# A change to a kernel

A Trainium2 kernel in raw Bass. Each change is traced through the code before it is run; then its result is given, and at the end why.

## The inputs

From the reference program:

~~~python
D_MODEL = 1024
BATCH = 1
SEQ = 256
DEPTH = 1
N_META = 16
SSD_EXPAND = 2
D_INNER = SSD_EXPAND * D_MODEL
SSD_HEADDIM = 64
SSD_HEADS = D_INNER // SSD_HEADDIM
SSD_GROUPS = 4
SSD_HPG = SSD_HEADS // SSD_GROUPS
D_STATE = 128
CONV_K = 4
CONV_DIM = D_INNER + 2 * SSD_GROUPS * D_STATE
CHUNK = 256
DT_MIN = 1e-3
DT_MAX = 1e-1
MLA_HEADS = 16
QK_NOPE = 64
QK_ROPE = 32
V_HEAD = 64
Q_LORA = 384
KV_LORA = 256
ROPE_THETA = 10000.0
Q_BLOCK = 128
N_EXPERTS = 32
TOP_K = 4
D_EXPERT = D_MODEL
SWIGLU_ALPHA = 1.702
SWIGLU_LIMIT = 7.0
MOE_BLOCK = 256
EPS = 1e-5
MLA_EPS = 1e-6
IN_SPLITS = [
    D_INNER,
    D_INNER + CONV_DIM,
    D_INNER + CONV_DIM + SSD_HEADS,
    D_INNER + CONV_DIM + SSD_HEADS + Q_LORA,
    D_INNER + CONV_DIM + SSD_HEADS + Q_LORA + KV_LORA + QK_ROPE,
]
IN_COLS = IN_SPLITS[-1] + 2 * D_MODEL
kernel_name = "meta_ssd_mla_gated_moe_block"
~~~

The reference program's inputs, by name, type and shape:

~~~text
x: float32 [1, 256, 1024]
meta_tokens: float32 [16, 1024]
norm_mix: float32 [1, 1024]
w_in: float32 [1, 1024, 7872]
conv_w: float32 [1, 4, 3072]
conv_b: float32 [1, 3072]
dt_bias: float32 [1, 32]
a_log: float32 [1, 32]
d_skip: float32 [1, 32]
ssd_norm: float32 [1, 2048]
w_ssd_out: float32 [1, 2048, 1024]
q_norm: float32 [1, 384]
w_uq: float32 [1, 384, 1536]
kv_norm: float32 [1, 256]
w_ukv: float32 [1, 256, 2048]
w_o: float32 [1, 1024, 1024]
w_out: float32 [1, 1024, 1024]
norm_ffn: float32 [1, 1024]
w_router: float32 [1, 1024, 32]
b_router: float32 [1, 32]
w_mlp1: float32 [1, 32, 1024, 2048]
b_mlp1: float32 [1, 32, 2048]
w_mlp2: float32 [1, 32, 1024, 1024]
b_mlp2: float32 [1, 32, 1024]
norm_final: float32 [1024]
~~~

## The kernel

This version passes the check below. Parts that the changes do not touch are left out, as marked.

~~~python
import concourse.bass as bass
from concourse import mybir
from contextlib import ExitStack
F32 = mybir.dt.float32
F32R = mybir.dt.float32r
I32 = mybir.dt.int32
ALU = mybir.AluOpType
ACT = mybir.ActivationFunctionType
AX = mybir.AxisListType
P = 128
D = 1024
KD = D // P
# ... lines 13 to 27 left out
E = 32
# ... lines 29 to 51 left out
NSLOT, SLOT = 6, 4096
PIECE = KD * P
NSPLIT = 3
UNIT = 4096
W1_UNITS, W2_UNITS = 4, 2
E_UNITS = W1_UNITS + W2_UNITS
# ... lines 58 to 60 left out
EXTRA_AT = [0, 11264]
# ... lines 62 to 70 left out
def meta_ssd_mla_moe(nc, x, meta, slabs, vecs, rows, wts, b1, b2, out):
    ctx = ExitStack()
    with ctx:
# ... lines 74 to 105 left out
        def v(name, i=0, n=None):
            a, b = VEC[name]
            return vec[:, a + i:(b if n is None else a + i + n)]
# ... lines 109 to 171 left out
        actT = w(4096, 512).rearrange("p (j t) -> p j t", j=4)
# ... lines 173 to 178 left out
        actT_last = xgT
# ... lines 180 to 219 left out
        w1_in = [sem(f"w1_in{i}") for i in range(W1_UNITS)]
        w1_odd_in = [sem(f"w1_odd_in{i}") for i in range(W1_UNITS)]
        w2_in = [sem(f"w2_in{i}") for i in range(W2_UNITS)]
        extra_in = [sem(f"extra_in{i}") for i in range(len(EXTRA_AT))]
        up_used, down_used = sem("up_used"), sem("down_used")
# ... lines 225 to 260 left out
        down_done, ob_ready, scattered = sem("down_done"), sem("ob_ready"), sem("scattered")
# ... lines 262 to 288 left out
        w1_sb = [ring[:, s * SLOT:s * SLOT + UNIT] for s in W1_SLOT]
        w1_odd = [w(at, UNIT) for at in ODD_AT]
        w2_sb = [ring[:, s * SLOT:s * SLOT + UNIT] for s in W2_SLOT]
        extra = [w(at, UNIT // 2) for at in EXTRA_AT]
# ... lines 293 to 301 left out
        def _(sp):
# ... lines 303 to 305 left out
            sp.dma_start(xtok[:, 1, :], x[P - NMETA:2 * P - NMETA, :]).then_inc(x_in[1], 16)
            sp.dma_start(xtok[0:TAIL, 2, :], x[2 * P - NMETA:SEQ, :]).then_inc(x_in[2], 16)
            def unit_of(e, u):
                return wts[bass.ds((e * E_UNITS + u) * P, P), :]
            def load_w1(e, u, odd):
                buf, arrival = (w1_odd, w1_odd_in) if odd else (w1_sb, w1_in)
                sp.dma_start(buf[u], unit_of(e, u)).then_inc(arrival[u], 16)
            def load_w2(e, c):
                sp.dma_start(w2_sb[c], unit_of(e, W1_UNITS + c)).then_inc(w2_in[c], 16)
            def load_extra(i):
                half = unit_of(1, W1_UNITS)[:, i * (UNIT // 2):(i + 1) * (UNIT // 2)]
                sp.dma_start(extra[i], half).then_inc(extra_in[i], 16)
            for i, (name, n) in enumerate(SLABS):
                s = SLOT_OF[name]
                turn = NEIGHBOURS[s].index(name)
                if turn:
                    sp.wait_ge(*used[NEIGHBOURS[s][turn - 1]])
                sp.dma_start(slab(name), slabs[:, OFF[i]:OFF[i] + n]).then_inc(slab_in[s], 16)
                if name == "g0":
                    load_w1(1, 0, True)
                elif name == "so2":
                    sp.wait_ge(proj_done, len(UNITS))
                    for i in range(2):
                        sp.dma_start(b1all[i * E:(i + 1) * E, :].rearrange("e (j c) -> e j c", j=2),
                                     b1.rearrange("e (j i c) -> e j i c", j=2, i=2)[:, :, i, :]).then_inc(bias_in, 16)
                    for n in range(2):
                        sp.dma_start(b2all[SLOTS + n * E:SLOTS + (n + 1) * E, :], b2[:, n * 512:(n + 1) * 512]).then_inc(bias_in, 16)
                    load_w1(0, 0, False)
                    load_extra(0)
                elif name == "so3":
                    sp.wait_ge(yn_ready, NX)
                    sp.dma_start(xres[:, 0, :], x[0:P, :]).then_inc(xres_in, 16)
                    sp.dma_start(xres[:, 1, :], x[P:2 * P, :]).then_inc(xres_in, 16)
                    for n in range(2):
                        sp.dma_start(nfin[n], rows[:, D + n * 512:D + (n + 1) * 512]).then_inc(rows_in, 16)
            TURN = 11
            def load_up(e, t, odd):
                for u in range(W1_UNITS):
                    if u < W1_UNITS - 1:
                        sp.wait_ge(up_used, (t - 2) * (W1_UNITS - 1) + u + 1)
                    else:
                        sp.wait_ge(up_done, t - 1)
                    load_w1(e, u, odd)
            def load_down(e, t):
                sp.wait_ge(down_used, t)
                load_w2(e, 0)
                sp.wait_ge(down_done, t)
                load_w2(e, 1)
            sp.wait_ge(*used["so3"])
            load_w1(0, 3, False)
            sp.wait_ge(out_done, 2 * KD)
            load_w1(0, 1, False)
            load_w1(0, 2, False)
            sp.wait_ge(merged, 2 * KD)
            sp.dma_start(nf, rows[:, 0:D]).then_inc(rows_in, 16)
            load_w1(1, 1, True)
            load_w1(1, 2, True)
            load_extra(1)
            sp.wait_ge(*used["wout0"])
            load_w2(0, 0)
            sp.wait_ge(*used["wout1"])
            load_w2(0, 1)
            sp.wait_ge(xn_ready, 4)
            sp.wait_ge(h1_squared, 4)
            sp.wait_ge(h1_kept, 1)
            load_w1(1, 3, True)
            load_up(2, 2, 0)
            load_up(3, 3, 1)
            sp.wait_ge(down_done, 1)
            load_w2(1, 1)
            load_w2(2, 0)
            load_up(4, 4, 0)
            sp.wait_ge(down_done, 2)
            load_w2(2, 1)
            with sp.Fori(1, TURN) as i:
                for odd in (0, 1):
                    e = 2 * i + odd
                    load_up(e + 3, e + 3, 1 - odd)
                    load_down(e + 1, e + 1)
            for e in range(2 * TURN, E - 3):
# ... lines 386 to 395 stand in the diff
                    load_down(0, r * E)
                    with sp.Fori(0, E // 2 - 1) as i:
                        for odd in (0, 1):
                            e = 2 * i + odd
                            load_up(e + 2, r * E + e + 2, odd)
                            load_down(e + 1, r * E + e + 1)
                    load_down(E - 1, r * E + E - 1)
            for n in range(2):
                sp.wait_ge(y1_ready, n + 1)
                sp.dma_start(out[P:2 * P, n * 512:(n + 1) * 512], fin[:, 1, n * 512:(n + 1) * 512]).then_inc(y_out, 16)
            sp.wait_ge(y_out, 64)
        @block.gpsimd
        def _(pool):
            steps = 0
            def link(ins):
                nonlocal steps
                steps += 1
                ins.then_inc(pool_step, 1)
                pool.wait_ge(pool_step, steps)
            link(pool.memset(shifted[:, :], 0.0))
            pool.affine_select(out=shifted[:, :], in_=shifted[:, :], pattern=[[-1, 2 * P]], compare_op=ALU.not_equal, fill=1.0,
                               base=P - NMETA, channel_multiplier=1).then_inc(consts_ready, 1)
            pool.memset(sm(0, 16), 0.0)
            pool.memset(As[:, :], 0.0)
            pool.memset(mid[:, 2, :], 0.0).then_inc(meta_zero, 1)
            pool.memset(xraw[:, :, 0:3], 0.0).then_inc(zeros_ready, 1)
            pool.wait_ge(consts_ready, 1)
            pool.tensor_tensor(ident2[:, :], ident[:, 0:E + 1], ident[:, E:2 * E + 1], ALU.add)
            link(pool.memset(ones[:, :], 1.0))
            link(pool.memset(tri[:, :], 1.0))
            link(pool.affine_select(out=tri[:, 0:P], in_=tri[:, 0:P], pattern=[[1, P]], compare_op=ALU.is_ge, fill=0.0,
                                    base=0, channel_multiplier=-1))
            link(pool.memset(keymask[:, :], 0.0))
            link(pool.affine_select(out=keymask[:, L - P:L], in_=keymask[:, L - P:L], pattern=[[-1, P]],
                                    compare_op=ALU.is_ge, fill=NEG, base=0, channel_multiplier=1))
            pool.iota(iota_slot1[:, :], pattern=[[1, SLOTS]], base=1, channel_multiplier=0,
                      allow_small_or_imprecise_dtypes=True)
            pool.iota(iota_slot[:, :], pattern=[[1, SLOTS]], base=0, channel_multiplier=0,
                      allow_small_or_imprecise_dtypes=True).then_inc(consts_ready, 1)
            for c in range(NX):
                pool.wait_ge(proj_read, U["z", c] + 1)
                link(pool.tensor_scalar(ztanh[:, c % 2, :], ztanh[:, c % 2, :], 1.0, None, ALU.add))
                if c:
                    pool.wait_ge(y2_ready, c)
                pool.tensor_tensor(zw, ztanh[:, c % 2, :], zcopy[:, c % 2, :], ALU.mult).then_inc(zw_ready, 1)
            pool.wait_ge(diff_ready, NX)
            pool.wait_ge(diff2_ready, NX)
            pool.memset(PW[:, :, :], -1.0).then_inc(moe_zero, 1)
            for c in range(NX):
                pool.wait_ge(y2_hi_ready, c + 1)
                pool.tensor_tensor(y2_lo[:, c, :], y2T[:, c, :], y2_hi[c], ALU.subtract).then_inc(y2_lo_ready, 1)
            pool.wait_ge(merged, 2 * KD)
            pool.memset(wpad[:, :, :], 0.0).then_inc(moe_zero, 1)
            pool.wait_ge(rows_in, 48)
            for b in range(2):
                for n in range(2):
                    half = slice(n * 512, (n + 1) * 512)
                    pool.wait_ge(h1_ready, 2 * b + n + 1)
                    pool.tensor_tensor(xn[:, b, half], h1[:, b, half], nf[:, half], ALU.mult).then_inc(xn_ready, 1)
            pool.wait_ge(h2_copied, 1)
            pool.tensor_tensor(fin[:, 0, 512:D], h2_copy, nfin[1][:, :], ALU.mult).then_inc(h2_scaled, 1)
        @block.scalar
        def _(a):
            a.wait_ge(meta_zero, 1)
            for b in ORDER:
                n = BLOCKS[b][1]
                a.wait_ge(x_in[b], 16 if b else 32)
                a.activation(junk[0:n, b, :], xtok[0:n, b, :], ACT.Square, accum_out=ssx[0:n, b:b + 1]).then_inc(x_squared, 1)
            def unit(kind, i):
                u = U[kind, i]
                a.wait_ge(proj_done, u + 1)
                return bank[u % 2]
            def hn_hi_of(i):
                a.wait_ge(hnN_ready, i + 1)
                a.activation(hn_hi[:, 4 * i:4 * i + 4, :], hnN[:, 4 * i:4 * i + 4, :], ACT.Copy).then_inc(hn_hi_ready, 1)
            def hi_of(p):
                a.wait_ge(*arrived(PIECES[p][0]))
                if p >= NSPLIT:
                    a.wait_ge(*PIECES[p - NSPLIT][2])
                a.activation(split[p % NSPLIT][:, 0], piece(p), ACT.Copy).then_inc(hi_ready, 1)
# ... lines 476 to 661 left out
            def expert_round(r):
# ... lines 663 to 666 left out
                def actT_of(t, actT=actT):
                    a.wait_ge(act_trans, t + 1)
                    a.activation(actT[:, :, :].rearrange("p j t -> p (j t)"), bank[7][:, :], ACT.Copy,
                                 scale=0.5).then_inc(actT_ready, 1)
                def ob_of(t, at=6):
                    a.wait_ge(down_done, t + 1)
                    a.activation(ob[:, :], bank[at][:, :], ACT.Copy).then_inc(ob_ready, 1)
                def step(t, gathers, routing):
# ... lines 675 to 682 left out
                    if not gathers:
                        actT_of(t + 1, actT_last)
                    ob_of(t)
                if r is FIRST:
# ... lines 687 to 696 left out
                step(t0, True, r is FIRST)
# ... lines 698 to 700 left out
                if r is FIRST:
# ... lines 702 to 705 left out
            FIRST = 0
            cm = []
            expert_round(FIRST)
# ... lines 709 to 728 left out
        def _(d):
# ... lines 730 to 743 left out
            def rsqrt(y, val, tmp, done=None):
# ... lines 745 to 750 left out
                if done is None:
# ... lines 752 to 1001 left out
            for u in range(PSO - PG):
# ... lines 1003 to 1006 left out
                chunks = [] if g is None else range(CHUNKS_PER_GROUP * g, CHUNKS_PER_GROUP * (g + 1))
                if stage is not None:
# ... lines 1009 to 1013 left out
                elif stage == 1:
                    newton(rs, val, tmp)
                    newton(rs, val, tmp)
                elif stage == 2:
# ... lines 1018 to 1100 left out
            def expert_round(r, first):
# ... lines 1102 to 1112 left out
                def pick(e, link, gathers):
                    again(hot_ready, t0 + e)
                    link(d.tensor_copy(pw[:, :], PW[:, 0:2, bass.ds(e, 1)].rearrange("p i o -> p (i o)")))
                    if gathers is not None:
# ... lines 1117 to 1154 left out
                n0 = 0 if first else (r - 1) * PER_ROUND + FIRST_ROUND + 1
                at = n0 + (1 if first else 2)
                if first:
# ... lines 1158 to 1202 left out
        def _(pe):
# ... lines 1204 to 1442 left out
            def wout_unit(b, n, ks):
                for k in ks:
                    if (b, n) == (0, 0) and k >= KD - 2:
                        pe.wait_ge(merged, KD + k + 1)
                    elif (b, n, k) == (0, 0, 0):
# ... lines 1448 to 1469 left out
            wout_unit(1, 1, range(0, 3))
            logits(0, 0)
            logits(0, 1)
            h1_transposes(1, 0)
            wout_unit(1, 1, range(3, KD)).then_inc(wout_done, 1)
            logits(1, 0)
            h1_transposes(1, 1)
            def keep_h1(b, n):
                return mm(bank[2 * b + n][:, :], ident[:, :], h1[:, b, n * 512:(n + 1) * 512], True, False)
            keep_h1(0, 0)
            logits(1, 1)
            keep_h1(0, 1)
            keep_h1(1, 0)
            pe.wait_ge(mask_ready, 1)
            mm(bank[6][:, 0:E], tri[:, 0:P], mask[:, 0, :])
            mm(bank[6][:, E:2 * E], ones[:, :], mask[:, 0, :], True, False)
            pe.wait_ge(mask_ready, 2)
            mm(bank[6][:, E:2 * E], tri[:, 0:P], mask[:, 1, :], False, True).then_inc(pos_done, 1)
            keep_h1(1, 1).then_inc(h1_kept, 1)
            def weights_trans():
                pe.wait_ge(route_ready, 1)
                pe.wait_ge(actT_ready, 1)
                for b in range(2):
                    last = pe.transpose(bank[7][:, b * P:(b + 1) * P], wpad[:, b, :], ident[:, :])
                last.then_inc(w_trans, 1)
            def down_bias():
                pe.wait_ge(wT_ready, 1)
                pe.wait_ge(bias_in, 64)
                for b in range(2):
                    for n in range(2):
                        rows = slice(SLOTS + n * E, SLOTS + (n + 1) * E)
                        mm(bank[2 * b + n][:, :], wTs[rows, b * P:(b + 1) * P], b2all[rows, :], False, False)
            def gather(t):
                pe.wait_ge(hot_ready, t + 1)
                for b in range(2):
                    for j in range(2):
                        last = mm(bank[7][j * SLOTS:(j + 1) * SLOTS, :], hot[:, b, :], xn[:, b, j * 512:(j + 1) * 512], b == 0, b == 1)
                last.then_inc(gather_done, 1)
            def gather_first():
                pe.wait_ge(hot_ready, 1)
                for half, done in ((0, low_gathered), (1, gather_done)):
                    for j in range(4):
                        k = 4 * half + j
                        for b in range(2):
                            last = mm(bank[7 - half][:, j * SLOTS:(j + 1) * SLOTS], xn[:, b, k * P:(k + 1) * P], hot[:, b, :], b == 0, b == 1)
                    last.then_inc(done, 1)
            def counts():
                mm(bank[6][:, SEQ:SEQ + E], ones[:, :], mask[:, 0, :], True, False)
                mm(bank[6][:, SEQ:SEQ + E], ones[:, :], mask[:, 1, :], False, True).then_inc(pos_done, 1)
            def gather_trans(t):
                pe.wait_ge(xg_ready, t)
                for j in range(4):
                    last = pe.transpose(bank[7][:, j * P:(j + 1) * P], xg[:, j * P:(j + 1) * P], ident[:, :])
                last.then_inc(xg_trans, 1)
            def act_transposes(t):
                pe.wait_ge(act_ready, t + 1)
                for j in range(4):
                    last = pe.transpose(bank[7][:, j * P:(j + 1) * P], act[:, j * P:(j + 1) * P], ident[:, :])
                last.then_inc(act_trans, 1)
            def scatter(t):
                pe.wait_ge(ob_ready, t + 1)
                pe.wait_ge(scat_ready, t + 1)
                for b in range(2):
                    for n in range(2):
                        rows = slice(n * SLOTS, (n + 1) * SLOTS)
                        mm(bank[2 * b + n][:, :], scat[rows, b * P:(b + 1) * P], ob[rows, :], False, False)
            def scatter_last(t):
                pe.wait_ge(ob_ready, t + 1)
                for b in range(2):
                    for n in range(2):
                        rows = slice(n * SLOTS, (n + 1) * SLOTS)
                        mm(bank[2 * b + n][:, :], scat_last[rows, b * P:(b + 1) * P], ob[rows, :], False, True).then_inc(scattered, 1)
            def hot_transposes(t, to=6):
                pe.wait_ge(hotw_ready, t + 1)
                for b in range(2):
                    last = pe.transpose(bank[to][:, b * P:(b + 1) * P], hotw[:, b, :, :].rearrange("p i s -> p (i s)"), ident[:, :])
                last.then_inc(scat_trans, 1)
            def up_bias(t, start=True):
                pe.wait_ge(bsel_ready, t + 1)
                for j in range(2):
# ... lines 1550 to 1556 stand in the diff
                    pe.wait_ge(xgT_ready, t + 1)
                weights, arrival = (w1_odd, w1_odd_in) if odd else (w1_sb, w1_in)
                for k in range(KD):
                    if first and k == 4:
# ... lines 1561 to 1567 stand in the diff
                            last = mm(bank[4 + i][j * SLOTS:(j + 1) * SLOTS, :],
                                      xgT[:, k % 4, (k // 4) * SLOTS:(k // 4 + 1) * SLOTS],
                                      weights[k // 2][:, at:at + 512], first and k == 0, k == KD - 1)
# ... lines 1571 to 1592 stand in the diff
                                  halves[k // 2][:, at:at + 512], k == 0, k == KD - 1)
                    if k == 3:
                        last.then_inc(down_used, 1)
                last.then_inc(down_done, 1)
            def expert_round(r):
                t0, pair0 = r * E, r * (E // 2)
                def step(t, pair, odd, gathers, scatters, routing, first=None):
                    def between(k):
                        if k == 2:
                            act_transposes(t)
                        elif k == 4:
                            if scatters:
                                scatter(t - 1)
                            hot_transposes(t)
                            if routing:
                                weights_trans()
                        elif k == 6 and gathers:
                            pe.wait_ge(actT_ready, t + 1)
                            if routing:
                                pe.wait_ge(wT_ready, 1)
# ... lines 1613 to 1628 stand in the diff
                    if r is FIRST and k == 2:
                        pe.wait_ge(bias_in, 64)
                        up_bias(t0, False)
                    if k == 6:
                        gather(t0 + 1)
                def last_transposes(t):
                    act_transposes(t)
                    pe.wait_ge(up_read, t + 1)
                    hot_transposes(t, 5)
                if r is FIRST:
                    gather_first()
                else:
                    gather(t0)
                    pe.wait_ge(ob_ready, t0)
                    pe.wait_ge(up_read, t0)
# ... lines 1644 to 1650 stand in the diff
                    step(1, 1, 0, True, True, False, first=1)
                    step(2, 1, 1, True, True, False)
                else:
                    step(t0, pair0, 1, True, False, False)
                with pe.Fori(1 if r is FIRST else 0, E // 2 - 2) as i:
                    step(t0 + 2 * i + 1, pair0 + i + 1, 0, True, True, False)
                    step(t0 + 2 * i + 2, pair0 + i + 1, 1, True, True, False)
                step(t0 + E - 3, pair0 + E // 2 - 1, 0, True, True, False)
                step(t0 + E - 2, pair0 + E // 2 - 1, 1, False, True, False)
                if r is FIRST:
# ... lines 1661 to 1667 stand in the diff
            pe.wait_ge(xn_ready, 4)
            cm = []
            expert_round(FIRST)
            with pe.If(cm[0] > SLOTS):
                with pe.Fori(1, SEQ // SLOTS) as r:
                    expert_round(r)
def pack_slabs(inp):
    import numpy as np
    w_in, w_ukv = inp["w_in"][0], inp["w_ukv"][0].reshape(KVL, MH, NOPE + VH)
    def rows(a):
        return a.reshape(-1, P, a.shape[1]).transpose(1, 0, 2).reshape(P, -1)
    parts = {"dkv": np.concatenate([w_in[:, DT0:DT0 + HEADS_S], w_in[:, KV0:KV0 + KVL + ROPE]], axis=1),
             "qa": w_in[:, QA0:QA0 + QL], "B": w_in[:, B0:B0 + 512], "C": w_in[:, C0:C0 + 512],
             "ukv": np.concatenate([w_ukv[:, :, :NOPE].reshape(KVL, -1), w_ukv[:, :, NOPE:].reshape(KVL, -1)], axis=1)}
    uq = inp["w_uq"][0].reshape(QL, MH // 2, 2, QH)
    uq = np.concatenate([uq[:, :, 0], uq[:, :, 1, NOPE:], uq[:, :, 1, :NOPE]], axis=2).reshape(QL, -1)
    for i in range(2):
        parts[f"uq{i}"] = uq[:, 768 * i:768 * (i + 1)]
        parts[f"wo{i}"] = inp["w_o"][0][:, 512 * i:512 * (i + 1)]
        parts[f"wout{i}"] = inp["w_out"][0][:, 512 * i:512 * (i + 1)]
    for i in range(4):
        parts[f"xs{i}"] = w_in[:, XS0 + 512 * i:XS0 + 512 * (i + 1)]
        parts[f"z{i}"] = w_in[:, Z0 + 512 * i:Z0 + 512 * (i + 1)]
        parts[f"g{i}"] = w_in[:, G0 + 512 * i:G0 + 512 * (i + 1)]
        parts[f"so{i}"] = inp["w_ssd_out"][0][:, 256 * i:256 * (i + 1)]
    return np.concatenate([rows(parts[name]) for name, _ in SLABS], axis=1)
def pack_experts(inp):
    import numpy as np
    up = inp["w_mlp1"][0].reshape(E, W1_UNITS, 2, P, 2, 512, 2).transpose(0, 1, 3, 2, 4, 6, 5).reshape(E, W1_UNITS, P, UNIT)
    down = inp["w_mlp2"][0].reshape(E, W2_UNITS, 4, P, D).transpose(0, 1, 3, 2, 4).reshape(E, W2_UNITS, P, UNIT)
    return np.concatenate([up, down], axis=1).reshape(E * E_UNITS * P, UNIT)
def pack_vectors(inp):
    import numpy as np
    def cols(a):
        return a.reshape(-1, P).T
    pos = np.arange(L, dtype=np.float32)
    inv = np.float32(10000.0) ** (-np.arange(0, ROPE, 2, dtype=np.float32) / np.float32(ROPE))
    ang = np.concatenate([pos[:, None] * inv[None, :], np.zeros((NB * P - L, 16), np.float32)])
    angq = ang[NMETA:L].reshape(2, P, 16).transpose(1, 0, 2).reshape(P, -1)
    blocks = {
        "norm_mix": cols(inp["norm_mix"][0]), "norm_ffn": cols(inp["norm_ffn"][0]),
        "conv_w": np.roll(inp["conv_w"][0].reshape(4, 24, P), 8, axis=1).transpose(2, 1, 0).reshape(P, -1),
        "conv_b": np.roll(cols(inp["conv_b"][0]), 8, axis=1), "ssd_norm": cols(inp["ssd_norm"][0]),
        "d_skip": cols(np.repeat(inp["d_skip"][0], 64)), "q_norm": cols(inp["q_norm"][0]),
        "kv_norm": cols(inp["kv_norm"][0]),
        "cos": np.cos(ang).reshape(NB, P, 16).transpose(1, 0, 2).reshape(P, -1),
        "sin": np.sin(ang).reshape(NB, P, 16).transpose(1, 0, 2).reshape(P, -1),
        "cosq": np.cos(angq), "sinq": np.sin(angq),
        "w_router": inp["w_router"][0].reshape(KD, P, E).transpose(1, 0, 2).reshape(P, -1),
    }
    for name in ("dt_bias", "a_log", "b_router"):
        blocks[name] = np.broadcast_to(inp[name][0][None, :], (P, E))
    return np.concatenate([blocks[name] for name in VEC], axis=1).astype(np.float32)
def kernel(**inputs):
    import numpy as np
    import concourse.bacc as bacc
    from concourse.bass_utils import run_bass_kernel_spmd
    inp = {k: np.asarray(a) for k, a in inputs.items()}
    arrays = {
        "x": inp["x"][0], "meta": inp["meta_tokens"], "slabs": pack_slabs(inp), "vecs": pack_vectors(inp),
        "rows": np.broadcast_to(np.concatenate([inp["norm_ffn"][0], inp["norm_final"]])[None, :], (P, 2 * D)),
        "wts": pack_experts(inp), "b1": inp["b_mlp1"][0].reshape(E, 2, 512, 2).transpose(0, 1, 3, 2).reshape(E, 2 * DE),
        "b2": inp["b_mlp2"][0],
    }
    arrays = {f"{k}_dram": np.ascontiguousarray(a) for k, a in arrays.items()}
    nc = bacc.Bacc("TRN2", target_bir_lowering=False, num_devices=1, dynamic_dma_scratch_size=1024)
    args = [nc.dram_tensor(k, a.shape, mybir.dt.from_np(a.dtype), kind="ExternalInput").ap() for k, a in arrays.items()]
    out = nc.dram_tensor("out_dram", (SEQ, D), F32, kind="ExternalOutput").ap()
    meta_ssd_mla_moe(nc, *args, out)
    r = run_bass_kernel_spmd(nc, [arrays], core_ids=[0])
    return r.results[0]["out_dram"].reshape(1, SEQ, D)
~~~

## The check

Each version is built for the chip and then run in the instruction-level simulator with its race detector on. The run must end, and the outputs must be finite and agree with the reference within bounds. A version can fail by a data race, a semaphore race, a deadlock, NaN or inf, wrong values, a read of memory that it has not written, or a refusal by the build. The simulator fills memory that was never written with NaN and refuses most reads of bytes that still belong to an earlier tile.

## Change 1, to the kernel above

~~~diff
--- before.py
+++ after.py
@@ -386,10 +386,15 @@
                 load_down(e + 1, e + 1)
                 load_up(e + 3, e + 3, (e + 1) % 2)
             load_down(E - 2, E - 2)
-            load_down(E - 1, E - 1)
+            sp.wait_ge(up_used, (E - 2) * (W1_UNITS - 1) + 1)
+            sp.dma_start(w1_sb[0], unit_of(E - 1, W1_UNITS)).then_inc(w1_in[0], 16)
+            sp.wait_ge(up_used, (E - 2) * (W1_UNITS - 1) + 2)
+            for at, n, arrival in ((0, 2048, w1_in[1]), (2048, 1024, extra_in[0]), (3072, 1024, extra_in[1])):
+                sp.dma_start(w1_sb[1][:, at:at + n], unit_of(E - 1, W1_UNITS + 1)[:, at:at + n]).then_inc(arrival, 16)
             sp.wait_ge(count_ready, 1)
             cm = sp.value_load(cmax_i[0:1, 0:1], min_val=0, max_val=SEQ)
             with sp.If(cm > SLOTS):
+                sp.wait_ge(down_done, E)
                 with sp.Fori(1, SEQ // SLOTS) as r:
                     load_up(0, r * E, 0)
                     load_up(1, r * E + 1, 1)
@@ -1550,7 +1555,7 @@
                     for i in range(2):
                         mm(bank[4 + i][j * SLOTS:(j + 1) * SLOTS, :], bsel[i * E:(i + 1) * E, :],
                            b1all[i * E:(i + 1) * E, j * 512:(j + 1) * 512], start, False)
-            def up(t, pair, odd, between, first=False):
+            def up(t, pair, odd, between, first=False, later=False):
                 if first:
                     pe.wait_ge(xgT_low_ready, 1)
                 else:
@@ -1561,7 +1566,8 @@
                         pe.wait_ge(xgT_ready, 1)
                     between(k)
                     if k % 2 == 0:
-                        pe.wait_ge(arrival[k // 2], 16 * (pair + 1))
+                        extra_use = 1 if later and not odd and k < 4 else 0
+                        pe.wait_ge(arrival[k // 2], 16 * (pair + 1 + extra_use))
                     for i in range(2):
                         for j in range(2):
                             at = k % 2 * 2048 + j * 1024 + i * 512
@@ -1571,22 +1577,28 @@
                     if k % 2 and k < KD - 1:
                         last.then_inc(up_used, 1)
                 last.then_inc(up_done, 1)
-            def down(t, to=6, actT=actT, between=None, first=None):
+            def down(t, to=6, actT=actT, between=None, first=None, later=False, final=False):
                 halves = [w2_sb[0][:, 0:UNIT // 2], w2_sb[0][:, UNIT // 2:UNIT], w2_sb[1][:, 0:UNIT // 2], w2_sb[1][:, UNIT // 2:UNIT]]
                 if first == 1:
                     halves[0:2] = extra
+                if final:
+                    halves = [w1_sb[0][:, 0:UNIT // 2], w1_sb[0][:, UNIT // 2:UNIT], w1_sb[1][:, 0:UNIT // 2], w1_sb[1][:, UNIT // 2:UNIT]]
                 pe.wait_ge(actT_ready, t + 1)
                 if between is None:
                     pe.wait_ge(scat_ready, t + 1)
                 for k in range(KD):
                     if between is not None and k == (2 if to == 4 else 4):
                         between()
-                    if k == 4:
-                        pe.wait_ge(w2_in[1], 16 * (t + 1))
+                    if final and k in (0, 4):
+                        pe.wait_ge(w1_in[k // 4], 16 * (E // 2 + 1))
+                    elif final and k >= 6:
+                        pe.wait_ge(extra_in[k - 6], 32)
+                    elif k == 4:
+                        pe.wait_ge(w2_in[1], 16 * t if later else 16 * (t + 1))
                     elif first == 1 and k in (0, 2):
                         pe.wait_ge(extra_in[k // 2], 16)
                     elif k == 0:
-                        pe.wait_ge(w2_in[0], 16 if first == 0 else 16 * t)
+                        pe.wait_ge(w2_in[0], 16 if first == 0 else 16 * (t - 1) if later else 16 * t)
                     for j in range(2):
                         at = k % 2 * 1024 + j * 512
                         last = mm(bank[to][j * SLOTS:(j + 1) * SLOTS, :], actT[:, k % 4, (k // 4) * SLOTS:(k // 4 + 1) * SLOTS],
@@ -1613,16 +1625,16 @@
                             gather(t + 2)
                     pe.wait_ge(up_read, t + 1)
                     up_bias(t + 1)
-                    up(t + 1, pair, odd, between)
+                    up(t + 1, pair, odd, between, later=r is not FIRST)
                     if gathers:
                         gather_trans(t + 2)
                     if routing:
                         down_bias()
                     if gathers:
-                        down(t, first=first)
+                        down(t, first=first, later=r is not FIRST)
                     else:
                         pe.wait_ge(scat_ready, t + 1)
-                        down(t, between=lambda: last_transposes(t + 1))
+                        down(t, between=lambda: last_transposes(t + 1), later=r is not FIRST)
                 def first_between(k):
                     if r is FIRST and k == 4:
                         counts()
@@ -1644,7 +1656,7 @@
                     pe.wait_ge(scat_ready, t0)
                     up_bias(t0)
                     gather_trans(t0)
-                up(t0, pair0, 0, first_between, r is FIRST)
+                up(t0, pair0, 0, first_between, r is FIRST, r is not FIRST)
                 gather_trans(t0 + 1)
                 if r is FIRST:
                     step(0, 0, 1, True, False, True, first=0)
@@ -1661,7 +1673,7 @@
                     pe.wait_ge(count_ready, 1)
                     cm.append(pe.value_load(cmax_i[0:1, 0:1], min_val=0, max_val=SEQ))
                 pe.wait_ge(up_read, t0 + E)
-                down(t0 + E - 1, 4, actT_last, lambda: scatter(t0 + E - 2))
+                down(t0 + E - 1, 4, actT_last, lambda: scatter(t0 + E - 2), later=r is not FIRST, final=r is FIRST)
                 pe.wait_ge(scat_ready, t0 + E)
                 scatter_last(t0 + E - 1)
             FIRST = 0
~~~

### Trace

1. Hunks in order.
 - SP tail: `load_down(E - 1, E - 1)` is replaced by four DMAs that put expert 31's down weights in `w1_sb[0]` and `w1_sb[1]`. They count on `w1_in[0]`, `w1_in[1]`, `extra_in[0]`, `extra_in[1]`. Inside `sp.If`, a wait on `down_done` for E is added.
 - `up` gains `later` and raises the `w1_in` threshold for u = 0, 1 of even experts.
 - `down` gains `later` and `final`, with new `halves`, new waits, and lower `w2_in` thresholds in later rounds.
 - `step`, the opening `up` of a round, and the closing `down` pass these flags. No PSUM bank changes.

2. Are `w1_sb[0]` and `w1_sb[1]` free when overwritten? The last first-round user is even expert 30, since expert 31 takes `w1_odd`. `if k % 2 and k < KD - 1: last.then_inc(up_used, 1)` gives three increments per expert, at k = 1, 3, 5. After experts 0 to 29 the count is 90. Expert 30 makes it 91 at k=1, the last read of `weights[0]`, and 92 at k=3, the last read of `weights[1]`. SP waits 30*3+1 = 91 before writing `w1_sb[0]` and 92 before `w1_sb[1]`. The increment sits on the matmul itself, and the Trainium skill's PSUM page says engine-attached updates fire on completion, with matmuls completing in program order. Both buffers are therefore free, slot by slot.

3. Could the SP queue block before those waits? `load_down(30, 30)` comes first: it waits `down_used` >= 30 and `down_done` >= 30, met by down(29). In `step(t)`, `up(t + 1,...)` is issued before `down(t,...)`, so up(30) precedes down(29) and 91 and 92 are already reached. The removed call carried `down_used` >= 31 and `down_done` >= 31, which guarded only `w2_sb`. Nothing now overwrites `w2_sb` there. Down(30) reads `w2_sb`, loaded by `load_down(30)`, and needs nothing from the deleted call.

4. Which values does `final` wait for? Even experts 0, 2, ..., 30 make 16 loads of each `w1_in[u]`: `load_w1(0, ...)` directly, then `load_up` for 2, 4, ..., 30. That is 256. The new load brings `w1_in[0]` and `w1_in[1]` to 272. The PE waits `16 * (E // 2 + 1)` = 272 at k=0 and k=4, with `k // 4` picking index 0 and 1. `extra_in[0]` and `extra_in[1]` each hold 16 from `load_extra`, and the new pieces bring each to 32, the value waited at k=6 and k=7.

5. Does each arrival cover the columns read? `w1_sb[0]` is loaded whole with 4096 columns and serves k = 0..3. In `w1_sb[1]`, k = 4, 5 read columns 0:2048, covered by `w1_in[1]`. For k=6, `at` is 0 or 512 inside `halves[3]`, so columns 2048:3072, under `extra_in[0]`. For k=7, columns 3072:4096 fall under `extra_in[1]`. The pieces 2048+1024+1024 sum to 4096 with no gap. The source is `unit_of(31, 4)` and `unit_of(31, 5)`, the two down units; `pack_experts` puts down after the four up units. The last row is (31*6+5)*128+127 = 24575, inside 32*6*128 = 24576 rows.

6. Can different DMAs meet one wait? The DMA page warns about two DMAs in flight on one semaphore. The 256 on `w1_in[0]` is consumed by the PE before expert 30's k=0, hence before `up_used` 91; the 272 increments start after that. The same holds for `w1_in[1]`, waited at k=2, before 92. The `extra_in` 16 values were consumed in down(1), far earlier on the same PE queue that produced 92. The three DMAs of the loop use three different semaphores. No shared count is left.

7. Later rounds, `w2_in`. First-round loads of `w2_in[0]`: expert 0, then 2 to 30, that is 30 loads, 480; expert 1 used `extra`. Down(30) waits 16*30 = 480. Round 1 begins at t=32: the load gives 496, the wait `16 * (t - 1)` is 496. `w2_in[1]` has experts 0 to 30, 496; down(30) waits 16*31 = 496. At t=32 the load gives 512 and the wait `16 * t` is 512. Each later expert adds one load of each, so the offsets stay constant: at t=63, 992 and 1008 on both sides.

8. Later rounds, `w1_in`. Round 1, expert 0: pair = 16, `extra_use` = 1 for k = 0, 2, so 16*18 = 288, and 272+16 = 288. For k = 4, 6, u = 2, 3 hold 256+16 = 272 and the wait is 16*17 = 272. Odd buffers are untouched and `extra_use` is 0. Round 2 starts with pair = 32: 16*34 = 544 against 272+256+16 = 544. `odd` and `k` are Python values, and `later` is `r is not FIRST`, so the flag is decided while tracing; `t` and `pair` stay expressions as in existing waits.

9. Does round 1 overwrite `w1_sb[0]` while down(31) still reads it? `load_up(0, 32, 0)` waits only `up_used` 91, already met. The added `sp.wait_ge(down_done, E)` closes this: down_done reaches 32 only at the end of down(31). Its place before the `Fori` over `r` is enough, because in later rounds expert 31 uses `w2_sb` again, `final` being `r is FIRST`. No cycle forms: the PE reaches down(31) with its DMAs already issued, and its `count_ready` value load depends on no SP action in the `If`.

10. Argument positions: `up(t0, pair0, 0, first_between, r is FIRST, r is not FIRST)` maps to `first`, `later`. In `down`, `final` is tested before `k == 4`, so no `w2_in` wait of 512 remains in round one. `to=4`, `actT_last` and the scatter at k=2 are as before, and `down_used` still rises at k=3, so `load_down(0, 32)` can see 32.

11. Could another buffer share these slots at the end? The definitions of `fin` and its neighbours are left out. Results of the final scatter need `scattered`, which follows down(31) on the PE. The new matmul operands are `ring` slices like `w2_sb`, so the operand kind is legal.

12. Weighing: every count matches in the first round, at round starts and later. The riskiest access is the write of expert 31's down weights into `w1_sb`, closed before by the `up_used` waits of 91 and 92 and after by `sp.wait_ge(down_done, E)`. What remains is a possible alias in unseen lines. The forecast is that the version should pass.

Verdict before the run: it passes the check (chance of passing: 92 in 100).

### Result

The version passed the check. It also gave the right result on a Trainium2 chip.

## Why change 1 passed

A near version deadlocked:

~~~text
DeadlockException: Deadlock detected!
simulate(): machine quiescent with 40 timeline(s) still parked — deadlock:
  core 0 I-156: parked on SemWait { wait: SyncWait { sync_type: semaphore, id: 241, ant_name: Some("down_done"), wait_mode: sem_ge_imm, wait_value: Some(1), wait_reg: None }, receive_overhead_ns: 0 }
  core 0 I-1772: parked on SemWait { wait: SyncWait { sync_type: semaphore, id: 241, ant_name: Some("down_done"), wait_mode: sem_ge_imm, wait_value: Some(1), wait_reg: None }, receive_overhead_ns: 8 }
[cut]
~~~

From that version to this one:

~~~diff
--- before.py
+++ after.py
@@ -1578,9 +1578,9 @@
                         last.then_inc(up_used, 1)
                 last.then_inc(up_done, 1)
-            def down(t, to=6, actT=actT, between=None, first=None, later=False, last=False):
+            def down(t, to=6, actT=actT, between=None, first=None, later=False, final=False):
                 halves = [w2_sb[0][:, 0:UNIT // 2], w2_sb[0][:, UNIT // 2:UNIT], w2_sb[1][:, 0:UNIT // 2], w2_sb[1][:, UNIT // 2:UNIT]]
                 if first == 1:
                     halves[0:2] = extra
-                if last:
+                if final:
                     halves = [w1_sb[0][:, 0:UNIT // 2], w1_sb[0][:, UNIT // 2:UNIT], w1_sb[1][:, 0:UNIT // 2], w1_sb[1][:, UNIT // 2:UNIT]]
                 pe.wait_ge(actT_ready, t + 1)
@@ -1590,7 +1590,7 @@
                     if between is not None and k == (2 if to == 4 else 4):
                         between()
-                    if last and k in (0, 4):
+                    if final and k in (0, 4):
                         pe.wait_ge(w1_in[k // 4], 16 * (E // 2 + 1))
-                    elif last and k >= 6:
+                    elif final and k >= 6:
                         pe.wait_ge(extra_in[k - 6], 32)
                     elif k == 4:
@@ -1674,5 +1674,5 @@
                     cm.append(pe.value_load(cmax_i[0:1, 0:1], min_val=0, max_val=SEQ))
                 pe.wait_ge(up_read, t0 + E)
-                down(t0 + E - 1, 4, actT_last, lambda: scatter(t0 + E - 2), later=r is not FIRST, last=r is FIRST)
+                down(t0 + E - 1, 4, actT_last, lambda: scatter(t0 + E - 2), later=r is not FIRST, final=r is FIRST)
                 pe.wait_ge(scat_ready, t0 + E)
                 scatter_last(t0 + E - 1)
~~~

The easiest place to break is a Python name inside `down`. Its inner loop rebinds a local on every matmul: `last = mm(bank[to]...`. The passing version calls the flag `final`, which nothing rebinds, so `if final and k in (0, 4)` is true only in the closing call with `final=r is FIRST`.

In the near version the flag was `last`. In `down(0)` it is False while `halves` is chosen and at k=0. After the first `mm` the name holds an instruction object, which counts as true. At k=4 the PE then waits on `w1_in[1]` for `16 * (E // 2 + 1)` = 272 instead of on `w2_in[1]`.

Only experts 0 and 2 have loaded that buffer by then, so the count stops at 32. `down(0)` never ends and `down_done` stays at 0. The message shows two waits on `down_done` for 1: likely SP's `sp.wait_ge(down_done, 1)` and ScalarE's `ob_of(0)`. The PE's own entry is not in the printed part.

The rule comes from the code, as ordinary Python scoping. With the name right, the counts agree: expert 31's weights raise `w1_in` to 272 and `extra_in` to 32. `up_used` 91 and 92 free the slots, and `sp.wait_ge(down_done, E)` guards reuse in later rounds.

The trace in hindsight. The forecast was right. Steps 2 to 9 decided it with the semaphore counts, which recount correctly: 91 and 92, 272, 32, 480 and 496, 288 and 544. Step 10 relied on `final` being "tested before `k == 4`" but did not ask whether the loop rebinds the flag, the fault of the near version.

Step 9 is unsupported in "with its DMAs already issued": no line orders SP's issue before the PE reaches `down(31)`; the waits for 272 and 32 make the PE wait for the data. Its finding of no cycle stands.

Step 11 rested on left-out lines; the pass settles that possible alias for the run made.

To carry over. When a helper gains a flag that is tested inside an unrolled Python loop, check that no assignment in that helper reuses the flag's name. A rebound flag can change the semaphore waits from the second trip on.
